# Start-up phase: first loads split over two DMA queues, TensorE warm-up transposes, and layer-0 up-projection stores deferred into the V projection

A Trainium2 kernel in Tile, reviewed for correctness before it was run.

## The reference

~~~python
import jax, jax.numpy as jnp
from jax import lax
import numpy as np
D_MODEL = 1024
BATCH = 1
SEQ = 512
DEPTH = 2
PLE_DIM = 256
N_MIXERS = 2
N_FOX_LAYERS = (DEPTH + 1) // 2
N_DIL_LAYERS = DEPTH // 2
FOX_HEADS = 16
FOX_HEAD_DIM = D_MODEL // FOX_HEADS
FOX_WIDTH = FOX_HEADS * FOX_HEAD_DIM
FOX_IN = 4 * FOX_WIDTH + FOX_HEADS
QUERY_BLOCK = 128
FORGET_BIAS_CENTER = 2.0
DIL_PATTERN = ((128, 1), (512, 4), (2048, 16))
DIL_GROUPS = len(DIL_PATTERN)
DIL_HEADS_PER_GROUP = 8
DIL_HEAD_DIM = D_MODEL // DIL_HEADS_PER_GROUP
DIL_HEADS = DIL_GROUPS * DIL_HEADS_PER_GROUP
DIL_QKV = DIL_HEADS * DIL_HEAD_DIM
DIL_WIDTH = DIL_HEADS_PER_GROUP * DIL_HEAD_DIM
DIL_IN = 3 * DIL_QKV + DIL_WIDTH
ALIBI_MAX_EXP = 8.0
RMS_EPS = 1e-6
kernel_name = "fox_dilated_hybrid_trunk"
def rms_norm(x, g):
    xf = x.astype(jnp.float32)
    y = xf * lax.rsqrt(jnp.mean(xf * xf, axis=-1, keepdims=True) + RMS_EPS)
    return (y * g.astype(jnp.float32)).astype(x.dtype)
def alibi_slopes(n):
    return 2.0 ** (-ALIBI_MAX_EXP * jnp.arange(1, n + 1, dtype=jnp.float32) / n)
def fox_mixer(h, w_in, b_f, w_out):
    B, S, _ = h.shape
    proj = h @ w_in
    q = proj[..., :FOX_WIDTH].reshape(B, S, FOX_HEADS, FOX_HEAD_DIM)
    k = proj[..., FOX_WIDTH:2 * FOX_WIDTH].reshape(B, S, FOX_HEADS, FOX_HEAD_DIM)
    v = proj[..., 2 * FOX_WIDTH:3 * FOX_WIDTH].reshape(B, S, FOX_HEADS, FOX_HEAD_DIM)
    z = proj[..., 3 * FOX_WIDTH:4 * FOX_WIDTH]
    f_logit = proj[..., 4 * FOX_WIDTH:]
    log_f = jax.nn.log_sigmoid((f_logit + b_f).astype(jnp.float32))
    c = jnp.cumsum(log_f, axis=1)
    nb = S // QUERY_BLOCK
    qb = q.reshape(B, nb, QUERY_BLOCK, FOX_HEADS, FOX_HEAD_DIM).transpose(1, 0, 2, 3, 4)
    cqb = c.reshape(B, nb, QUERY_BLOCK, FOX_HEADS).transpose(1, 0, 3, 2)
    qpos = jnp.arange(S).reshape(nb, QUERY_BLOCK)
    kpos = jnp.arange(S)
    ck = c.transpose(0, 2, 1)
    scale = FOX_HEAD_DIM ** -0.5
    def block(args):
        qi, ci, pi = args
        s = jnp.einsum('bqhd,bkhd->bhqk', qi, k).astype(jnp.float32) * scale
        s = s + ci[..., None] - ck[:, :, None, :]
        s = jnp.where((kpos[None, :] <= pi[:, None])[None, None], s, -jnp.inf)
        pr = jax.nn.softmax(s, axis=-1)
        return jnp.einsum('bhqk,bkhd->bqhd', pr.astype(v.dtype), v)
    o = lax.map(block, (qb, cqb, qpos))
    o = o.transpose(1, 0, 2, 3, 4).reshape(B, S, FOX_WIDTH)
    return (o * jax.nn.silu(z)) @ w_out
def dilated_window_attention(q, k, v, slopes, window, dilation):
    B, S, Hg, hd = q.shape
    L = S // dilation
    nW = window // dilation
    nb = -(-L // nW)
    Lp = nb * nW
    Bd = B * dilation
    def to_blocks(t):
        t = t.reshape(B, L, dilation, Hg, hd).transpose(0, 2, 1, 3, 4).reshape(Bd, L, Hg, hd)
        t = jnp.pad(t, ((0, 0), (0, Lp - L), (0, 0), (0, 0)))
        return t.reshape(Bd, nb, nW, Hg, hd)
    def with_prev(t):
        prev = jnp.pad(t, ((0, 0), (1, 0), (0, 0), (0, 0), (0, 0)))[:, :-1]
        return jnp.concatenate([prev, t], axis=2)
    qb = to_blocks(q)
    kk = with_prev(to_blocks(k))
    vv = with_prev(to_blocks(v))
    i = jnp.arange(nW)[:, None]
    j = jnp.arange(2 * nW)[None, :]
    dist = nW + i - j
    key_pos = (jnp.arange(nb)[:, None, None] - 1) * nW + j[None]
    valid = (dist >= 0)[None] & (dist <= nW)[None] & (key_pos >= 0)
    bias = -slopes.astype(jnp.float32)[:, None, None] * (dist * dilation).astype(jnp.float32)
    scale = hd ** -0.5
    s = jnp.einsum('znqhd,znkhd->znhqk', qb, kk).astype(jnp.float32) * scale + bias[None, None]
    s = jnp.where(valid[None, :, None], s, -jnp.inf)
    lse = jax.nn.logsumexp(s, axis=-1, keepdims=True)
    pr = jnp.exp(s - lse)
    o = jnp.einsum('znhqk,znkhd->znqhd', pr.astype(v.dtype), vv)
    o = o.reshape(Bd, Lp, Hg, hd)[:, :L]
    o = o.reshape(B, dilation, L, Hg, hd).transpose(0, 2, 1, 3, 4).reshape(B, S, Hg, hd)
    lse = lse[..., 0].transpose(0, 1, 3, 2).reshape(Bd, Lp, Hg)[:, :L]
    lse = lse.reshape(B, dilation, L, Hg).transpose(0, 2, 1, 3).reshape(B, S, Hg)
    return o, lse
def dilated_mixer(h, w_in, w_out):
    B, S, _ = h.shape
    proj = h @ w_in
    shp = (B, S, DIL_GROUPS, DIL_HEADS_PER_GROUP, DIL_HEAD_DIM)
    q = proj[..., :DIL_QKV].reshape(shp)
    k = proj[..., DIL_QKV:2 * DIL_QKV].reshape(shp)
    v = proj[..., 2 * DIL_QKV:3 * DIL_QKV].reshape(shp)
    z = proj[..., 3 * DIL_QKV:]
    slopes = alibi_slopes(DIL_HEADS).reshape(DIL_GROUPS, DIL_HEADS_PER_GROUP)
    outs, lses = [], []
    for g, (window, dilation) in enumerate(DIL_PATTERN):
        o, l = dilated_window_attention(q[:, :, g], k[:, :, g], v[:, :, g], slopes[g], window, dilation)
        outs.append(o)
        lses.append(l)
    wts = jax.nn.softmax(jnp.stack(lses), axis=0)
    o = jnp.sum(wts[..., None] * jnp.stack(outs).astype(jnp.float32), axis=0)
    o = o.astype(h.dtype).reshape(B, S, DIL_WIDTH)
    return (o * jax.nn.silu(z)) @ w_out
def setup_inputs(seed: int = 0) -> dict:
    key = jax.random.key(seed)
    ks = jax.random.split(key, 14)
    f32 = jnp.float32
    nrm = lambda k, shape, fan_in: jax.random.normal(k, shape, f32) * fan_in ** -0.5
    return {
        "x": jax.random.normal(ks[0], (BATCH, SEQ, D_MODEL), f32),
        "p": jax.random.normal(ks[1], (DEPTH, BATCH, SEQ, PLE_DIM), f32),
        "fox_norm": 1.0 + 0.02 * jax.random.normal(ks[2], (N_FOX_LAYERS, D_MODEL), f32),
        "fox_w_in": nrm(ks[3], (N_FOX_LAYERS, D_MODEL, FOX_IN), D_MODEL),
        "fox_b_f": FORGET_BIAS_CENTER + 0.5 * jax.random.normal(ks[4], (N_FOX_LAYERS, FOX_HEADS), f32),
        "fox_w_out": nrm(ks[5], (N_FOX_LAYERS, FOX_WIDTH, D_MODEL), FOX_WIDTH),
        "dil_norm": 1.0 + 0.02 * jax.random.normal(ks[6], (N_DIL_LAYERS, D_MODEL), f32),
        "dil_w_in": nrm(ks[7], (N_DIL_LAYERS, D_MODEL, DIL_IN), D_MODEL),
        "dil_w_out": nrm(ks[8], (N_DIL_LAYERS, DIL_WIDTH, D_MODEL), DIL_WIDTH),
        "ple_w_up": nrm(ks[9], (DEPTH, PLE_DIM, D_MODEL), PLE_DIM),
        "ple_w_gate": nrm(ks[10], (DEPTH, D_MODEL, D_MODEL), D_MODEL),
        "final_norm": 1.0 + 0.02 * jax.random.normal(ks[11], (D_MODEL,), f32),
    }
def reference(x, p, fox_norm, fox_w_in, fox_b_f, fox_w_out, dil_norm, dil_w_in, dil_w_out,
              ple_w_up, ple_w_gate, final_norm):
    h = x
    for i in range(DEPTH):
        j = i // N_MIXERS
        if i % N_MIXERS == 0:
            h = h + fox_mixer(rms_norm(h, fox_norm[j]), fox_w_in[j], fox_b_f[j], fox_w_out[j])
        else:
            h = h + dilated_mixer(rms_norm(h, dil_norm[j]), dil_w_in[j], dil_w_out[j])
        h = h + (p[i] @ ple_w_up[i]) * jax.nn.sigmoid(h @ ple_w_gate[i])
    return rms_norm(h, final_norm)
_drawn_inputs = setup_inputs
def setup_inputs(seed=0):
    import zlib
    import numpy as np
    out = dict(_drawn_inputs(seed))
    spreads = {}
    factors = {'fox_norm': 7.237, 'dil_norm': 8.0, 'final_norm': 2.831}
    for name, (base, spread) in spreads.items():
        noise = np.random.default_rng([zlib.crc32(name.encode()), seed]).standard_normal(out[name].shape)
        drawn = base * np.exp(spread * noise) if base else spread * noise
        out[name] = __import__('jax').numpy.asarray(drawn.astype(out[name].dtype))
    for name, factor in factors.items():
        out[name] = (out[name] * factor).astype(out[name].dtype)
    return out
~~~

## The kernel before

This version passed the check below.

Parts that the change does not touch are left out, as marked.

~~~python
from collections import deque
from contextlib import ExitStack
import concourse.bass as bass
import concourse.tile as tile
from concourse import mybir
from concourse._compat import with_exitstack
F32 = mybir.dt.float32
F32R = mybir.dt.float32r
I32 = mybir.dt.int32
AF = mybir.ActivationFunctionType
OP = mybir.AluOpType
PS = bass.MemoryType.PSUM
P, T, D, KT, NB = 128, 512, 1024, 8, 4
C = 512
BIG = 1e30
EPS = 1e-6
def f32(ap):
    return ap.bitcast(F32)
@with_exitstack
def trunk_kernel(ctx, tc, x, p, fox_norm, fox_w_in, fox_b_f, fox_w_out, dil_norm, dil_w_in,
                 dil_w_out, ple_w_up, ple_w_gate, final_norm, out):
    nc = tc.nc
    PE, ACT, DVE, POOL, SP = nc.tensor, nc.scalar, nc.vector, nc.gpsimd, nc.sync
    base = ctx.enter_context(tc.tile_pool(name="base", bufs=1))
    ps = ctx.enter_context(tc.tile_pool(name="ps", bufs=1, space=PS))
    dram = ctx.enter_context(tc.tile_pool(name="dram", bufs=1, space=bass.MemoryType.DRAM))
    uid = [0]
    def nm(s):
        uid[0] += 1
        return f"{s}_{uid[0]}"
    def bank(i):
        return ps.tile([P, 512], F32, tag=f"bank{i}", bufs=1, name=nm("ps"))
    class Stream:
        RAW, SPLIT, AHEAD, EARLY = 3, 5, 3, 1
        def __init__(self):
            self.items, self.raw, self.parts = [], {}, {}
            self.nd = self.ns = self.nu = 0
        def add(self, w, k0, nk, c0, cw, pad=0):
            self.items.append((w, k0, nk, c0, cw, pad))
            return len(self.items) - 1
        def _load(self, i):
            w, k0, nk, c0, cw, pad = self.items[i]
            t = base.tile([P, nk, pad or cw], F32, tag="wraw", bufs=self.RAW, name=nm("wraw"))
            if pad:
                POOL.memset(t, 0.0)
            src = w[k0 * P:(k0 + nk) * P, c0:c0 + cw].rearrange("(k p) c -> p k c", p=P)
            if i == 0:
                for k in range(nk):
                    self.before[k]()
                    SP.dma_start(t[:, k, :], src[:, k, :])
            else:
                SP.dma_start(t[:, :, :cw], src)
            self.raw[i] = t
        def _split(self, i):
            self._part(i, slice(None))
            self.raw.pop(i)
        def _part(self, i, k):
            t = self.raw[i]
            if i not in self.parts:
                self.parts[i] = tuple(base.tile(list(t.shape), F32R, tag=n, bufs=self.SPLIT, name=nm(n))
                                      for n in ("whi", "wlo"))
            hi, lo = self.parts[i]
            ACT.activation(hi[:, k], t[:, k], AF.Copy)
            DVE.tensor_tensor(lo[:, k], t[:, k], f32(hi)[:, k], OP.subtract)
        def first(self, k):
            self._part(0, slice(k, k + 1))
            if k == 1:
                self.raw.pop(0)
                self.ns = 1
        def pair(self, ia, ib, pool):
            assert ia == self.nu and ib == ia + 1
            self.nu += 2
            self.prefetch(ib + 1)
            ra, rb = self.raw.pop(ia), self.raw.pop(ib)
            self.ns = max(self.ns, ib + 1)
            self.prefetch(ib + 2)
            def split(src, n):
                hi = base.tile([P, KT, P], F32R, tag="whi", bufs=self.SPLIT, name=nm("whi"))
                lo = base.tile([P, KT, P], F32R, tag="wlo", bufs=self.SPLIT, name=nm("wlo"))
                ACT.activation(hi[:, :n], src, AF.Copy)
                DVE.tensor_tensor(lo[:, :n], src, f32(hi[:, :n]), OP.subtract)
                return [(hi[:, i:i + 4], lo[:, i:i + 4]) for i in range(0, n, 4)]
            a11, a12 = split(ra, KT)
            s1, s2 = (pool.tile([P, KT, P], F32, tag=f"ws{i}", bufs=1, name=nm("ws")) for i in range(2))
            DVE.tensor_tensor(s1[:, :4], rb[:, :4], rb[:, 4:], OP.add)
            DVE.tensor_tensor(s1[:, 4:], s1[:, :4], ra[:, :4], OP.subtract)
            q1, q2 = split(s1, KT)
            DVE.tensor_tensor(s2[:, :4], ra[:, :4], rb[:, :4], OP.subtract)
            DVE.tensor_tensor(s2[:, 4:], ra[:, 4:], s1[:, 4:], OP.subtract)
            q3, q4 = split(s2, KT)
            a22, = split(rb[:, 4:], 4)
            return a11, a12, a22, q1, q2, q3, q4
        def quad(self, i0, pool):
            assert i0 == self.nu
            self.nu += 4
            self.ns = max(self.ns, i0 + 4)
            self.prefetch(i0 + 3)
            a21, a11, a22 = (self.raw.pop(i) for i in range(i0, i0 + 3))
            def split(src):
                hi = base.tile([P, 4, 256], F32R, tag="whi", bufs=self.SPLIT, name=nm("whi"))
                lo = base.tile([P, 4, 256], F32R, tag="wlo", bufs=self.SPLIT, name=nm("wlo"))
                ACT.activation(hi, src, AF.Copy)
                DVE.tensor_tensor(lo, src, f32(hi), OP.subtract)
                return hi, lo
            def temp(i):
                return pool.tile([P, 4, 256], F32, tag=f"ws{i}", bufs=1, name=nm("ws"))
# ... lines 107 to 113 left out
            DVE.tensor_tensor(s3, a11, a21, OP.subtract)
            self.prefetch(i0 + 5)
            yield split(s3)
            a12 = self.raw.pop(i0 + 3)
            yield split(a12)
            yield split(a22)
            self.prefetch(i0 + 6)
            DVE.tensor_tensor(s2, a12, s2, OP.subtract)
            self.prefetch(i0 + 7)
            yield split(s2)
        def prefetch(self, n):
            while self.nd < min(n, len(self.items)):
                self._load(self.nd)
                self.nd += 1
        def get(self, i):
# ... lines 129 to 131 left out
            while self.ns < min(e, len(self.items)) and self.ns not in paired:
                self.prefetch(self.ns + 1)
                self._split(self.ns)
                self.ns += 1
            self.prefetch(i + 1 + self.AHEAD)
            return self.parts.pop(i)
    ws = Stream()
    paired = set()
    fw, dw = fox_w_in[0], dil_w_in[0]
    def tok_granules(w, c0, nk=KT):
        return [ws.add(w, k, 2, c0, 512) for k in range(0, nk, 2)]
    def feat_granule(w, c0):
        return ws.add(w, 0, KT, c0, P)
    g_up0 = [ws.add(ple_w_up[0], 0, 2, c * 512, 512) for c in range(2)]
    g_v = [tok_granules(fw, 2048)]
    g_f = ws.add(fw, 0, KT, 4096, 16, pad=P)
    g_v.append(tok_granules(fw, 2560))
    g_q, g_k, g_z = [], [], []
    for i in range(8):
        g_q.append(feat_granule(fw, i * P))
        g_k.append(feat_granule(fw, 1024 + i * P))
        g_z.append(feat_granule(fw, 3072 + i * P))
    g_fo = [tok_granules(fox_w_out[0], c * 512) for c in range(2)]
    g_g0 = [tok_granules(ple_w_gate[0], c * 512) for c in range(2)]
    g_up1 = [ws.add(ple_w_up[1], 0, 2, c * 512, 512) for c in range(2)]
    QUADS = ((0, 2), (1, 1), (1, 2))
    g_dv, g_dq, g_dk, g_dz = {}, {}, {}, {}
    z_after = {0: (0, 1), 2: (2, 3), 4: (4, 5), 7: (6, 7)}
    for hf in range(2):
        for g in range(3):
            c0 = 6144 + g * 1024 + hf * 512
            if (hf, g) in QUADS:
                g_dv[hf, g] = [ws.add(dw, k, 4, c0 + c, 256) for k, c in ((0, 256), (0, 0), (4, 256), (4, 0))]
                paired.update(g_dv[hf, g])
            else:
                g_dv[hf, g] = tok_granules(dw, c0)
        for j in range(4 * hf, 4 * hf + 4):
# ... lines 169 to 178 left out
    class Side:
        def __init__(self):
            self.q, self.t, self.gens = deque(), 0, deque()
        def push(self, fn, lag=0):
            self.q.append((self.t + lag, fn))
        def tick(self, n=1.0):
            self.t += 1
# ... lines 186 to 200 left out
    def drive(main, steps=1, at={}):
        for i, _ in enumerate(main):
            side.tick()
            step(steps if isinstance(steps, int) else steps[i])
            if i in at:
                at[i]()
# ... lines 207 to 209 left out
    tok = [0, 1, 2, 3]
    def token_rows(act, granules, lhs, evac, group=1, nk=KT, halves=False):
        tiles = [None] * NB
        assert not halves or group >= len(granules)
        ng = len(granules)
        for g0 in range(0, ng, group):
            parts = {}
            for b in range(NB):
                if tiles[b] is None:
                    tiles[b] = bank(tok[b])
                end = g0 + group >= ng
                cols = ((0, 256), (256, 512)) if halves and b == NB - 1 and end else ((0, 512),)
                for c0, c1 in cols:
                    for gi in range(g0, min(g0 + group, ng)):
                        if gi not in parts:
                            parts[gi] = ws.get(granules[gi])
                        wh, wl = parts[gi]
                        if gi == 0 and c0 > 0:
                            tiles[b] = rotate(tr)
                        o = tiles[b][:, c0:c1]
                        for kk in range(2):
                            k = 2 * gi + kk
                            xh, xl = lhs(act[0], k, b), lhs(act[1], k, b)
                            first, last = k == 0, k == nk - 1
                            PE.matmul(o, xh, wh[:, kk, c0:c1], start=first, stop=False)
                            PE.matmul(o, xh, wl[:, kk, c0:c1], start=False, stop=False)
                            PE.matmul(o, xl, wh[:, kk, c0:c1], start=False, stop=last)
                        if gi == ng - 1:
                            if len(cols) > 1:
                                evac(b, o, c0, c1)
                            else:
                                evac(b, o)
                        yield
# ... lines 243 to 247 left out
    def rotate(banks):
        banks.append(banks.pop(0))
        return bank(banks[-1])
    def feature_rows(act, granule, evac):
        wh, wl = ws.get(granule)
        t = rotate(mm)
        for k in range(KT):
            xh, xl = act[0][:, k, :], act[1][:, k, :]
            PE.matmul(t, wh[:, k, :], xh, start=(k == 0), stop=False)
            PE.matmul(t, wh[:, k, :], xl, start=False, stop=False)
            PE.matmul(t, wl[:, k, :], xh, start=False, stop=(k == KT - 1))
            if k % 2 == 1:
                if k == KT - 1:
                    evac(t)
                yield
    def pair_rows(xb, ia, ib, pool, dst_a, dst_b):
        a11, a12, a22, s1, s2, s3, s4 = ws.pair(ia, ib, pool)
        b1, b2, b3, b4 = (rotate(mm)[:, :256] for _ in range(4))
        p1, u2, u4 = (pool.tile([P, 256], F32, tag=f"sum{i}", bufs=1, name=nm("sum")) for i in range(3))
        def product(o, a, b, first, last):
            for k in range(4):
                ah, al, bh, bl = a[0][:, k, :], a[1][:, k, :], b[0][:, k, :], b[1][:, k, :]
                PE.matmul(o, ah, bh, start=(first and k == 0), stop=False, skip_group_check=not first)
                PE.matmul(o, ah, bl, start=False, stop=False, skip_group_check=not first)
                PE.matmul(o, al, bh, start=False, stop=(last and k == 3), skip_group_check=not first)
        def add(dst, bank_, other):
            d, v = dst
            last["sum"] = DVE.tensor_tensor(d, v(bank_), v(other), OP.add)
        plain = lambda t: t
        product(b1, a11, xb["11"], True, True)
        ACT.activation(p1, b1, AF.Copy)
# ... lines 279 to 297 left out
        yield
    def quad_rows(xb, i0, pool, temps, v):
        combos = ws.quad(i0, pool)
        ready = deque()
        b1, b2, b3, b4 = (rotate(mm) for _ in range(4))
# ... lines 303 to 307 left out
        def product(o, n, first):
            while len(ready) < 5:
                c = next(combos, None)
                if c is None:
                    break
                ready.append(c)
            wh, wl = ready.popleft()
            for r in range(2):
                oo = o[:, r * 256:(r + 1) * 256]
                for k in range(4):
                    xh, xl = (a[:, k, r * P:(r + 1) * P] for a in xb[n])
                    PE.matmul(oo, xh, wh[:, k, :], start=first and r == 0 and k == 0, stop=False,
                              skip_group_check=True)
                    PE.matmul(oo, xh, wl[:, k, :], start=False, stop=False, skip_group_check=True)
                    PE.matmul(oo, xl, wh[:, k, :], start=False, stop=(k == 3), skip_group_check=True)
        product(b1, "11", True)
        ACT.activation(p1, b1, AF.Copy)
# ... lines 325 to 342 left out
        yield
    last = {}
    def split_out(hi, lo, src):
        last["act"] = ACT.activation(hi, src, AF.Copy)
        DVE.tensor_tensor(lo, src, f32(hi), OP.subtract)
    ident = base.tile([P, P], F32, name="ident")
    def consts():
        POOL.memset(ident, 0.0)
        POOL.affine_select(out=ident, in_=ident, compare_op=OP.not_equal, fill=1.0, base=0,
                           pattern=[[-1, P]], channel_multiplier=1)
    def act_pair(name):
        hi = base.tile([P, KT, T], F32R, tag="acthi", bufs=2, name=nm(name))
        lo = base.tile([P, KT, T], F32R, tag="actlo", bufs=2, name=nm(name))
        return hi, lo
    def transpose_to(act, k0, b, src):
        t = rotate(tr)
        for i in range(4):
            PE.transpose(t[:, i * P:(i + 1) * P], src[:, i * P:(i + 1) * P], ident)
        tv = t.rearrange("p (k n) -> p k n", k=4)
        split_out(act[0][:, k0:k0 + 4, b * P:(b + 1) * P],
                  act[1][:, k0:k0 + 4, b * P:(b + 1) * P], tv)
    def load_gain(g, pool, name):
        t = pool.tile([P, D], F32, tag="gain", bufs=1, name=nm(name))
        SP.dma_start(t, bass.AP(tensor=g.tensor, offset=g.offset, ap=[[0, P], [1, D]]))
        return t
    def rstd_of(pool, ss):
        w = pool.tile([P, 5], F32, tag="rstd", bufs=4, name=nm("rstd"))
        ms, xh, y, t, part = (w[:, i:i + 1] for i in range(5))
        n = ss.shape[1]
        DVE.tensor_scalar(ms if n == 2 else part, ss[:, 0:1], ss[:, 1:2], EPS, OP.add, OP.add)
        if n == 3:
            DVE.tensor_tensor(ms, part, ss[:, 2:3], OP.add)
        DVE.tensor_scalar(y.bitcast(I32), ms.bitcast(I32), -0.5, 1597463007.0, OP.mult, OP.add)
        DVE.tensor_scalar(xh, ms, -0.5, None, OP.mult)
        for _ in range(3):
            DVE.scalar_tensor_tensor(t, y, xh, y, OP.mult, OP.mult)
            DVE.scalar_tensor_tensor(y, t, 1.5, y, OP.add, OP.mult)
        return y
    def square_sum(pool, src, acc):
        j = pool.tile([P, 512], F32, tag="junk", bufs=1, name=nm("junk"))
        ACT.activation(j[:, :src.shape[1]], src, AF.Square, scale=D ** -0.5, accum_out=acc)
    fox = ExitStack()
    vp = fox.enter_context(tc.tile_pool(name="foxv", bufs=1))
    xnT = act_pair("xnT")
    up_dram = [[dram.tile([P, D], F32, name=f"up{l}_dram{b}") for b in range(NB)] for l in range(2)]
    h_dram = [dram.tile([P, D], F32, name=f"h_dram{b}") for b in range(NB)]
    def load_p(L, pool):
        pin = pool.tile([P, NB, 256], F32, tag="pin", bufs=1, name=nm("pin"))
        SP.dma_start(pin, p[L, 0].rearrange("(p b) c -> p b c", p=P))
        return pin
    def p_columns(pool, pin, then=lambda k: None):
        pT = [pool.tile([P, 2, T], F32R, tag=f"pT{i}", bufs=1, name=nm("pT")) for i in range(2)]
        for k in range(2):
            t = rotate(tr)
            for b in range(NB):
                PE.transpose(t[:, b * P:(b + 1) * P], pin[:, b, k * P:(k + 1) * P], ident)
            split_out(pT[0][:, k, :], pT[1][:, k, :], t)
            then(k)
        return pT
    def up_rows(L, pool, pT, granules):
        for c in range(2):
            def evac(b, t):
                u = pool.tile([P, 512], F32, tag="upo", bufs=3, name=nm("upo"))
                ACT.activation(u, t, AF.Copy, scale=0.5)
                SP.dma_start(up_dram[L][b][:, c * 512:(c + 1) * 512], u)
            yield from token_rows(pT, [granules[c]], blk, evac, nk=2)
    with tc.tile_pool(name="start", bufs=1) as sp:
        consts()
        pin = sp.tile([P, NB, 256], F32, tag="pin", bufs=1, name=nm("pin"))
        def load_p0(k):
            SP.dma_start(pin[:, :, k * P:(k + 1) * P],
                         p[0, 0, :, k * P:(k + 1) * P].rearrange("(p b) c -> p b c", p=P))
        ws.before = [lambda: load_p0(0), lambda: load_p0(1)]
        ws.prefetch(1)
        x_in = base.tile([P, NB, D], F32, tag="qkh", bufs=1, name="x_in")
        xs = [x_in[:, b, :] for b in range(NB)]
        def load_x(b):
            SP.dma_start(xs[b], x[0, b * P:(b + 1) * P, :])
        load_x(0)
        ws.prefetch(2)
        load_x(1)
        gain = load_gain(fox_norm, sp, "gain")
        load_x(2)
        load_x(3)
        ACT.preload_act_table_set("natural_log_exp_and_others")
        def start_block(b):
            ss = sp.tile([P, 2], F32, tag="ss", bufs=2, name=nm("ss"))
            for c in range(2):
                square_sum(sp, xs[b][:, c * 512:(c + 1) * 512], ss[:, c:c + 1])
            rstd = rstd_of(sp, ss)
            xn = sp.tile([P, D], F32, tag="xn", bufs=2, name=nm("xn"))
            DVE.scalar_tensor_tensor(xn, xs[b], rstd, gain, OP.mult, OP.mult)
            for c in range(2):
                side.push(lambda c=c: transpose_to(xnT, 4 * c, b, xn[:, c * 512:(c + 1) * 512]), 1)
        vs = vp.tile([P, NB, 16, 2, 64], F32R, name="vs")
        def v_evac(c):
            def f(b, t):
                hs = slice(8 * c, 8 * c + 8)
                split_out(vs[:, b, hs, 0, :], vs[:, b, hs, 1, :], t.rearrange("p (h d) -> p h d", d=64))
            return f
        pT0 = p_columns(sp, pin, ws.first)
        with tc.issue_after(last["act"].ins):
            for n, _ in enumerate(up_rows(0, sp, pT0, g_up0)):
                side.tick()
                if n in (4, 7):
                    start_block((n - 4) // 3)
            side.flush()
        for n, _ in enumerate(token_rows(xnT, g_v[0], blk, v_evac(0), group=4)):
            side.tick()
            if n in (1, 4):
                start_block(2 + (n - 1) // 3)
    fp = fox.enter_context(tc.tile_pool(name="fox", bufs=1))
    wide = fp.tile([P, 512], F32, name="wide")
    DVE.memset(wide, 0.0)
    POOL.affine_select(out=wide[:, 384:512], in_=wide[:, 384:512], compare_op=OP.is_ge, fill=BIG,
                       base=0, pattern=[[-1, P]], channel_multiplier=1)
    qk = base.tile([P, 8, T], F32R, tag="qkh", bufs=1, name="qk")
    q1, q2, k1, k2 = ([qk[:, 2 * n + s, :] for s in range(2)] for n in range(4))
    for s in range(2):
        o = 64 * (1 - s)
        DVE.memset(f32(q2[s])[o:o + 64], 0.0)
        DVE.memset(f32(q2[s])[o:o + 2], 1.0)
        DVE.memset(f32(k2[s])[o:o + 64], 0.0)
    PTN = 1408
    pth, ptl = (fp.tile([P, PTN], F32R, name=n) for n in ("pth", "ptl"))
    DVE.memset(f32(pth)[:, 896:1024], 0.0)
    DVE.memset(f32(ptl)[:, 896:1024], 0.0)
    bf = fp.tile([16, 1], F32, name="bf")
    ACT.dma_start(bf, fox_b_f.rearrange("o h -> h o"))
    cc = fp.tile([P, T], F32R, name="cc")
    def f_evac(t):
        with tc.tile_pool(name="gate", bufs=1) as gp:
            u, e, w, l = (gp.tile([16, T], F32, name=nm("f")) for _ in range(4))
            ACT.activation(u, t[:16], AF.Identity, bias=bf)
            DVE.tensor_tensor(u, t[32:48], u, OP.add)
            DVE.scalar_tensor_tensor(e, u, -1.0, u, OP.mult, OP.max)
            ACT.activation(e, e, AF.Exp, scale=-1.0)
            DVE.tensor_scalar(w, e, 1.0, None, OP.add)
            ACT.activation(l, w, AF.Ln)
            DVE.scalar_tensor_tensor(e, w, 1.0, e, OP.subtract, OP.subtract)
            ACT.activation(w, l, AF.Exp, scale=-1.0)
            DVE.tensor_tensor(e, e, w, OP.mult)
            DVE.tensor_tensor(l, l, e, OP.subtract)
            DVE.scalar_tensor_tensor(l, u, 0.0, l, OP.min, OP.subtract)
            DVE.tensor_tensor_scan(u, l, l, 0.0, OP.add, OP.bypass)
            ACT.activation(cc[:16], u, AF.Copy)
            DVE.tensor_tensor(cc[64:80], u, f32(cc[:16]), OP.subtract)
            ACT.preload_act_table_set("exp_and_others")
    def f_rows():
        wh, wl = ws.get(g_f)
        DVE.tensor_copy(wh[:, :, 32:48], f32(wl)[:, :, :16])
        t = rotate(mm)
        for k in range(KT):
            PE.matmul(t, wh[:, k, :], xnT[0][:, k, :], start=(k == 0), stop=False)
            PE.matmul(t, wh[:, k, :], xnT[1][:, k, :], start=False, stop=(k == KT - 1))
            if k % 2:
                if k == KT - 1:
# ... lines 500 to 526 left out
    def fox_scores(st):
# ... lines 528 to 532 left out
        for s in range(2):
            pt = fp.tile([P, 1280], F32, tag="prob", bufs=2, name=nm("prob"))
            w = fp.tile([P, 12], F32, tag="fstat", bufs=4, name=nm("fstat"))
            st["p"].append(pt)
            off = 0
            for b in range(NB):
                n = (b + 1) * P
                t = bank(2 + b % 2)
                nn = max(n, 256)
                PE.matmul(t[:, :nn], q1[s][:, b * P:(b + 1) * P], k1[s][:, :nn], start=True, stop=False)
                PE.matmul(t[:, :nn], q2[s][:, b * P:(b + 1) * P], k2[s][:, :nn], start=False, stop=True)
                DVE.tensor_tensor_reduce(out=pt[:, off:off + n], in0=t[:, :n], in1=wide[:, 512 - n:],
                                         scale=1.0, scalar=3e38, op0=OP.add, op1=OP.min,
# ... lines 546 to 548 left out
                while len(late) > 1:
                    late.popleft()()
                late.append(lambda w=w, b=b, pr=pt[:, off:off + n]: normalize(w, b, pr))
                off += n
                if b > 0:
# ... lines 554 to 557 left out
    PTO = (0, 512, 1152, 896)
    held = deque()
    def fox_values(i, st, sz):
        oz = fp.tile([P, T], F32, tag="oz", bufs=1, name=nm("oz"))
        ozr = fp.tile([P, T], F32, tag="ozr", bufs=1, name=nm("ozr"))
        def turn(s, grp, o):
            t = rotate(tr)
            n = 0
            for kb in grp:
                for qb in range(kb, NB):
                    c = qb * (qb + 1) // 2 * P + kb * P
                    PE.transpose(t[:, n:n + P], st["p"][s][:, c:c + P], ident)
                    n += P
            return lambda: split_out(pth[:, o:o + n], ptl[:, o:o + n], t[:, :n])
        def value(s):
            ot = bank(6 + s)
            for kb in range(NB):
                q0 = min(kb, 2) * P
                n = T - q0
                o = PTO[kb]
                v = vs[:, kb, 2 * i + s].rearrange("p a d -> p (a d)")
                PE.matmul(ot[:, q0:], v, pth[:, o:o + n], start=(kb == 0), stop=False)
                PE.matmul(ot[:, q0:], v, ptl[:, o:o + n], start=False, stop=(kb == NB - 1))
            low = fp.tile([64, T], F32, tag="olow", bufs=1, name=nm("olow"))
            ACT.activation(low, ot[64:128], AF.Copy)
# ... lines 583 to 601 left out
        for _ in range(1):
            yield
        held.append(lambda: value(1))
    def release():
        while held:
# ... lines 607 to 611 left out
    for i in range(8):
# ... lines 613 to 617 left out
        sz = fp.tile([P, T], F32, tag="sz", bufs=2, name=nm("sz"))
        chain.extend((fox_scores(st), fox_values(i, st, sz)))
        drive(feature_rows(xnT, g_z[i], silu2_evac(sz)), (1 if i else 0, 1, 2, 1))
    chain.append(last_value())
    HT = 6
    def mid_layer(L, act, g_out, g_gate, resid, prev, g_next, done, halves=False, ready=None):
        env = {}
        def open_h():
            h = env["h"] = base.tile([P, NB, D], F32, tag="qkh", bufs=1, name=nm("h"))
            for b in range(NB):
                POOL.dma_start(h[:, b, :], resid(b))
        def open_mid():
            finish()
            prev.close()
            mp = env["pool"] = mid.enter_context(tc.tile_pool(name=f"mid{L}", bufs=1))
            env["up"] = mp.tile([P, NB, D], F32, name=nm("up"))
            env["hT"] = act_pair("hT")
            env["ss"] = mp.tile([P, NB, 3], F32, name=nm("ss"))
        def load_up():
            env["gain"] = load_gain(g_next, env["pool"], "gain")
            for b in range(NB):
                POOL.dma_start(env["up"][:, b, :], up_dram[L][b])
        def out_evac(c):
            def f(b, t):
                if "pool" not in env:
                    open_mid()
                h = env["h"][:, b, c * 512:(c + 1) * 512]
                DVE.tensor_tensor(h, t, h, OP.add)
                side.push(lambda: transpose_to(env["hT"], 4 * c, b, h), 2)
            return f
        drive(token_rows(act, g_out[0], blk, out_evac(0)), [1] * 11 + [100] + [1] * 4,
              at={HT: open_h, 11: ready or (lambda: None)})
        drive(token_rows(act, g_out[1], blk, out_evac(1)), at={3: load_up})
        mp, h, up, hT, ss = (env[n] for n in ("pool", "h", "up", "hT", "ss"))
        def gate_evac(c):
            def f(b, t, c0=0, c1=512):
                s = slice(c * 512 + c0, c * 512 + c1)
                th = mp.tile([P, 512], F32, tag="th", bufs=3, name=nm("th"))[:, :c1 - c0]
# ... lines 656 to 660 left out
                if halves and c == 0:
                    DVE.tensor_tensor(up[:, b, s], h[:, b, s], env["gain"][:, s], OP.mult)
                if s.stop == D:
                    done(b, mp, h, ss[:, b, :n + 1], env["gain"], up[:, b, :])
                elif halves and c == 1:
                    DVE.tensor_tensor(up[:, b, s], h[:, b, s], env["gain"][:, s], OP.mult)
            return f
        pin = load_p(1, mp) if L == 0 else None
        drive(token_rows(hT, g_gate[0], blk, gate_evac(0)))
        if L == 0:
            env["pT"] = p_columns(mp, pin)
        drive(token_rows(hT, g_gate[1], blk, gate_evac(1), group=4, halves=halves))
        return mp, env.get("pT")
    xn2T = []
    def to_dil(b, mp, h, ss, gain, hg):
        if b == 0:
            xn2T.append(act_pair("xn2T"))
        SP.dma_start(h_dram[b], h[:, b, :])
        rstd = rstd_of(mp, ss)
        xn = mp.tile([P, D], F32, tag="xn", bufs=2, name=nm("xn"))
        DVE.scalar_tensor_tensor(xn, h[:, b, :], rstd, gain, OP.mult, OP.mult)
        for c in range(2):
            side.push(lambda c=c: transpose_to(xn2T[0], 4 * c, b, xn[:, c * 512:(c + 1) * 512]), 10)
    mid = ExitStack()
    mp, pT1 = mid_layer(0, ozT, g_fo, g_g0, lambda b: rows(x[0])[b], fox, dil_norm, to_dil)
    drive(up_rows(1, mp, pT1, g_up1))
    side.flush()
    mid.close()
    dil = ExitStack()
    dp = dil.enter_context(tc.tile_pool(name="dil", bufs=1))
    xT = xn2T[0]
    d0, d1, d2 = (dp.tile([P, n], F32, name=f"dist{i}") for i, n in enumerate((256, P, P)))
# ... lines 693 to 707 left out
    qk = base.tile([P, 8, T], F32, tag="qkh", bufs=1, name="qk2")
    slope = lambda g, j: 2.0 ** (-8.0 * (g * 8 + j + 1) / 24)
    scale = 128 ** -0.5
    xb = {f"{i + 1}{h + 1}": [a[:, 4 * i:4 * i + 4, 256 * h:256 * h + 256] for a in xT]
# ... lines 712 to 715 left out
    def by_block(d):
        return lambda h: (d.rearrange("p (b r i) -> p r b i", b=4, r=4)[:, 2 * h:2 * h + 2],
                          lambda t: t.rearrange("p (r b i) -> p r b i", r=2, b=4))
    def by_residue(d):
        return lambda h: (d[:, 256 * h:256 * h + 256], lambda t: t)
    def combine_x():
        xf = dp.tile([P, 4, 4, 256], F32, tag="ozf", bufs=1, name="xf")
# ... lines 723 to 731 left out
    def dil_scores(j, st):
        bias0 = dp.tile([P, 256], F32, tag="bias0", bufs=1, name=nm("bias0"))
        bias1 = dp.tile([P, 256], F32, tag="bias1", bufs=1, name=nm("bias1"))
# ... lines 735 to 737 left out
        p0 = dp.tile([P, NB, 256], F32, tag="p0", bufs=1, name=nm("p0"))
        p1 = dp.tile([P, NB, 256], F32, tag="p1", bufs=1, name=nm("p1"))
        own = dp.tile([P, 8, 2], F32, tag="own", bufs=2, name=nm("own"))
        oth = dp.tile([P, 8, 2], F32, tag="oth", bufs=2, name=nm("oth"))
        st.update(p0=p0, p1=p1, own=own, oth=oth)
        q, k = st["q"], st["k"]
        for h in range(2):
            t = bank((3, 5 if j == 7 else 6)[h])
            for b in (2 * h, 2 * h + 1):
                c0 = P if b == 0 else 0
                o = (b % 2) * 256
                PE.matmul(t[:, o + c0:o + 256], q[0][:, b * P:(b + 1) * P],
                          k[0][:, max(b - 1, 0) * P:(b + 1) * P], start=True, stop=True)
            for b in (2 * h, 2 * h + 1):
                c0 = P if b == 0 else 0
                o = (b % 2) * 256
                DVE.tensor_tensor_reduce(out=p0[:, b, c0:], in0=t[:, o + c0:o + 256], in1=bias0[:, c0:],
# ... lines 755 to 759 left out
        for h in range(2):
            t = bank((3, 5 if j == 7 else 6)[h])
            for r in (2 * h, 2 * h + 1):
                for g in (1, 2):
                    o = (r % 2) * 256 + (g - 1) * P
                    PE.matmul(t[:, o:o + P], q[g][:, r, :], k[g][:, r, :], start=True, stop=True)
            for r in (2 * h, 2 * h + 1):
                o = (r % 2) * 256
# ... lines 768 to 773 left out
        da = dram.tile([P, 4, 2], F32, tag="sta", bufs=2, name=nm("sta"))
        db = dram.tile([P, 4, 2], F32, tag="stb", bufs=2, name=nm("stb"))
        for d, c in ((da, 0), (db, 4)):
            for n in range(4):
                SP.dma_start(d.rearrange("(m i) n s -> i m n s", m=4)[:, :, n, :],
                             own[32 * n:32 * n + 32, c:c + 4, :])
        SP.dma_start(oth[:, 4:8, :], da)
        SP.dma_start(oth[:, 0:4, :], db)
    LAG = 4
    def dil_values(j, st):
# ... lines 784 to 787 left out
        w = dp.tile([P, 4, 8], F32, tag="alpha", bufs=2, name=nm("alpha"))
# ... lines 789 to 797 left out
        for b in range(NB):
            c0 = P if b == 0 else 0
            DVE.tensor_scalar(p0[:, b, c0:], p0[:, b, c0:], w[:, 0, b:b + 1], None, OP.mult)
            ACT.activation(p1[:, b, :], p1[:, b, :], AF.Copy, scale=w[:, 0, 4 + b:5 + b])
            if b % 1 == 1 - 1 and b < NB - 1:
                yield
        for _ in range(1 if j < 7 else 4):
            yield
        pt0 = dp.tile([P, 7, P], F32, tag="pt0", bufs=1, name=nm("pt0"))
        pt1 = dp.tile([P, 8, P], F32, tag="pt1", bufs=1, name=nm("pt1"))
        for pp, pt, lo in ((p0, pt0, 1), (p1, pt1, 0)):
            for h in range(2):
                t = rotate(tr)
                first = lo if h == 0 else 0
                for n in range(first, 4):
                    m = 4 * h + n
                    PE.transpose(t[:, n * P:(n + 1) * P], pp[:, m // 2, (m % 2) * P:(m % 2 + 1) * P], ident)
                src = t[:, first * P:].rearrange("p (n q) -> p n q", q=P)
                if h == 0 or pp is p1:
                    ACT.activation(pt[:, 4 * h + first - lo:4 * h + 4 - lo, :], src, AF.Copy)
                else:
                    DVE.tensor_copy(pt[:, 4 * h + first - lo:4 * h + 4 - lo, :], src)
# ... lines 820 to 841 left out
    def gate_rows(ja, jb):
        z = [dp.tile([P, T], F32, tag="sz", bufs=2, name=nm("sz")) for _ in range(2)]
# ... lines 844 to 855 left out
    def to_blocks(v):
        d = dram.tile([NB, P, 512], F32, tag="vd", bufs=2, name=nm("vd"))
# ... lines 858 to 863 left out
    for hf in range(2):
        v = [dp.tile([P, NB, 512], F32, tag=f"v{g}", bufs=1, name=nm("v"))
             for g in range(3)]
        for g in range(3):
# ... lines 868 to 872 left out
            if hf == 0 and g == QUADS[0][1]:
                combine_x()
                ozf = dp.tile([P, 8, T], F32, tag="ozf", bufs=1, name="ozf")
# ... lines 876 to 900 left out
    def to_out(b, mp, h, ss, gain, hg):
        rstd = rstd_of(mp, ss)
        o = mp.tile([P, D], F32, tag="o", bufs=2, name=nm("o"))
# ... lines 904 to 925 left out
_INS = ['x', 'p', 'fox_norm', 'fox_w_in', 'fox_b_f', 'fox_w_out', 'dil_norm', 'dil_w_in', 'dil_w_out',
        'ple_w_up', 'ple_w_gate', 'final_norm']
_OUTS = [((1, 512, 1024), 'float32')]
def kernel(**inputs):
# ... lines 930 to 936 left out
    for name in _INS:
        a = _np.ascontiguousarray(inputs[name])
        arrays[f"in_{name}_dram"] = a
        args.append(nc.dram_tensor(f"in_{name}_dram", a.shape, _mybir.dt.from_np(a.dtype), kind="ExternalInput").ap())
    for i, (shape, dtype) in enumerate(_OUTS):
        dt = _mybir.dt.from_np(_np.dtype(dtype))
        args.append(nc.dram_tensor(f"out_{i}_dram", shape, dt, kind="ExternalOutput").ap())
# ... lines 944 to 949 left out
~~~

## The change

The change shortens the start of the kernel. The first weight granule is issued from the ACT queue while `p` arrives as one SP transfer, and 18 identity transposes into an idle PSUM bank keep TensorE active before real data lands. The eight layer-0 up-projection stores no longer sit among the input loads. They are collected in `stores`, held in eight `upo` buffers, and issued one per step during the second half of the `g_v[0]` loop of the V projection.

~~~diff
--- before.py
+++ after.py
@@ -45,10 +45,9 @@
                 POOL.memset(t, 0.0)
             src = w[k0 * P:(k0 + nk) * P, c0:c0 + cw].rearrange("(k p) c -> p k c", p=P)
             if i == 0:
                 for k in range(nk):
-                    self.before[k]()
-                    SP.dma_start(t[:, k, :], src[:, k, :])
+                    ACT.dma_start(t[:, k, :], src[:, k, :])
             else:
                 SP.dma_start(t[:, :, :cw], src)
             self.raw[i] = t
         def _split(self, i):
@@ -401,28 +400,32 @@
         return pT
     def up_rows(L, pool, pT, granules):
         for c in range(2):
             def evac(b, t):
-                u = pool.tile([P, 512], F32, tag="upo", bufs=3, name=nm("upo"))
+                u = pool.tile([P, 512], F32, tag="upo", bufs=(8, 3)[L], name=nm("upo"))
                 ACT.activation(u, t, AF.Copy, scale=0.5)
-                SP.dma_start(up_dram[L][b][:, c * 512:(c + 1) * 512], u)
+                store = lambda: SP.dma_start(up_dram[L][b][:, c * 512:(c + 1) * 512], u)
+                if L == 0:
+                    stores.append(store)
+                else:
+                    store()
             yield from token_rows(pT, [granules[c]], blk, evac, nk=2)
+    stores = []
     with tc.tile_pool(name="start", bufs=1) as sp:
         consts()
-        pin = sp.tile([P, NB, 256], F32, tag="pin", bufs=1, name=nm("pin"))
-        def load_p0(k):
-            SP.dma_start(pin[:, :, k * P:(k + 1) * P],
-                         p[0, 0, :, k * P:(k + 1) * P].rearrange("(p b) c -> p b c", p=P))
-        ws.before = [lambda: load_p0(0), lambda: load_p0(1)]
+        pin = load_p(0, sp)
         ws.prefetch(1)
+        idle = bank(7)
+        for n in range(18):
+            PE.transpose(idle[:, n % 4 * P:(n % 4 + 1) * P], ident, ident)
+        ws.prefetch(2)
         x_in = base.tile([P, NB, D], F32, tag="qkh", bufs=1, name="x_in")
         xs = [x_in[:, b, :] for b in range(NB)]
         def load_x(b):
             SP.dma_start(xs[b], x[0, b * P:(b + 1) * P, :])
         load_x(0)
-        ws.prefetch(2)
+        gain = load_gain(fox_norm, sp, "gain")
         load_x(1)
-        gain = load_gain(fox_norm, sp, "gain")
         load_x(2)
         load_x(3)
         ACT.preload_act_table_set("natural_log_exp_and_others")
         def start_block(b):
@@ -450,8 +453,11 @@
         for n, _ in enumerate(token_rows(xnT, g_v[0], blk, v_evac(0), group=4)):
             side.tick()
             if n in (1, 4):
                 start_block(2 + (n - 1) // 3)
+            if n > 7:
+                with tc.issue_after(last["act"].ins):
+                    stores.pop(0)()
     fp = fox.enter_context(tc.tile_pool(name="fox", bufs=1))
     wide = fp.tile([P, 512], F32, name="wide")
     DVE.memset(wide, 0.0)
     POOL.affine_select(out=wide[:, 384:512], in_=wide[:, 384:512], compare_op=OP.is_ge, fill=BIG,
~~~

## The check

The check is the build for the chip, then a run in the instruction-level simulator with its race detector on. The run must end, and the outputs must be finite and agree with the reference within bounds. The ways it can end:

A. it passes
B. a data race: two accesses to the same memory (SBUF, PSUM or DRAM) that nothing orders, a PSUM bank conflict among them
C. a semaphore race: a wait that different increments can meet, or an increment or clear that is not ordered with a wait and can change what the wait sees
D. deadlock or hang: instructions wait on each other for ever, whether the build finds the cycle, the simulator stops, or the run times out
E. NaN or inf turns up in an output or on the way
F. wrong values: finite, but they differ from the reference by more than the check allows
G. a read of memory that was never written or still holds another tile's data, or an access out of bounds
H. the build refuses the kernel: no space, an operand or instruction that the hardware rules do not allow, or a check of the builder such as low-precision accumulation
I. the chip stops the program with an error

## The review, before the run

**Deferred stores (least trusted).** Formerly `evac` issued its store at once. Now it builds `store = lambda: SP.dma_start(up_dram[L][b][:, c * 512:(c + 1) * 512], u)` and, for layer 0, appends it to `stores`.
- `b` and `u` belong to one call of `evac`, so each closure keeps its own pair.
- `c` is the loop variable of the generator `up_rows`. `evac` and the lambda share that one cell, and nothing binds it as `lambda c=c:` does elsewhere in this file.

The stores run inside the later loop over `token_rows(xnT, g_v[0], ...)`. By then `up_rows(0, ...)` is exhausted and `c` is 1. All eight stores therefore address columns 512:1024:
- Pops 1 to 4 put the `c = 0` results of blocks 0 to 3 into the right half.
- Pops 5 to 8 overwrite that half with the `c = 1` results.
- Columns 0:512 of the four `up0_dram` tiles are written by nothing.

In `mid_layer(0, ...)`, `load_up` runs `POOL.dma_start(env["up"][:, b, :], up_dram[L][b])` over all 1024 columns. Half of that source was never written and holds the simulator's NaN fill. `up` is the up-projection factor of the layer-0 gate, on which `h` and then the output depend. Layer 1 calls `store()` immediately and is correct.

**Store count.** `up_rows` yields 4 blocks × 2 column halves, so 8 closures are queued. The V loop has 4 blocks × 4 granules = 16 yields. `if n > 7` pops on n = 8..15, which is 8 pops. None is left over, and all are traced before the `start` pool closes.

**`upo` slots.** There are 8 buffers for 8 tiles, all written before the first store, so there is no slot deadlock. Layer 1 keeps 3 buffers with immediate stores.

**Ordering of doubled stores.** Two stores now hit the same right half of each DRAM tile. Tile tracks that write-after-write, so it is not a race.

**`issue_after`.** The block traces only an SP DMA, while `last["act"]` is on ACT. At most the hint does nothing. Data order still comes from the dependency on `u`.

**SBUF space, per partition.**
- Base: `wraw` 12 KiB, `whi`/`wlo` 40, `acthi`/`actlo` 64, `qkh` 16 and `ident` 0.5 give 132.5 KiB.
- `vs` adds 32 KiB.
- Start pool: `pin` 4, `pT` 8, `upo` 16, `gain` 4, `xn` 8, `junk` 2 and small tiles give about 42.2 KiB.

The total is near 206.7 KiB. The Trainium skill's SBUF page leaves about 208 KiB on trn2 after the descriptor scratch. It is tight but fits, unless the omitted lines hold more.

**Warm-up transposes.** `idle = bank(7)` is one full bank, and `n % 4 * P` stays inside its 512 columns. `ident` is produced on POOL by `consts()` and tracked. The tile is never read. A later user of the `bank7` tag waits for its release, and no cycle follows.

**First granule.** `ACT.dma_start(t[:, k, :], src[:, k, :])` covers both k slices of granule 0. `ws.before` is gone together with its only user. `load_p(0, sp)` uses the same `(p b) c -> p b c` layout as the two half loads it replaces.

**Prefetch order.** `ws.prefetch(2)` only moves ahead of the `x` loads. Two raw tiles fit in three slots.

**Numerics.** No arithmetic changes apart from the missing half.

The program should build. The first bad event is a read of DRAM that was never written. The main uncertainty is whether the simulator reports that read itself or the NaN it carries downstream.

Chances: A 2%, B 1%, C 1%, D 1%, E 35%, F 3%, G 53%, H 3%, I 1%.

Forecast: G

## The result

The version produced NaN or inf.

~~~text
NonfiniteError: up0_dram0_69 has 65536 nan elements, 50%
~~~

## The repair

A later version passed the same check. Against the failing version:

~~~diff
--- before.py
+++ after.py
@@ -397,19 +397,19 @@
                 PE.transpose(t[:, b * P:(b + 1) * P], pin[:, b, k * P:(k + 1) * P], ident)
             split_out(pT[0][:, k, :], pT[1][:, k, :], t)
             then(k)
         return pT
     def up_rows(L, pool, pT, granules):
         for c in range(2):
             def evac(b, t):
                 u = pool.tile([P, 512], F32, tag="upo", bufs=(8, 3)[L], name=nm("upo"))
                 ACT.activation(u, t, AF.Copy, scale=0.5)
-                store = lambda: SP.dma_start(up_dram[L][b][:, c * 512:(c + 1) * 512], u)
+                store = lambda c=c: SP.dma_start(up_dram[L][b][:, c * 512:(c + 1) * 512], u)
                 if L == 0:
                     stores.append(store)
                 else:
                     store()
             yield from token_rows(pT, [granules[c]], blk, evac, nk=2)
     stores = []
     with tc.tile_pool(name="start", bufs=1) as sp:
         consts()
         pin = load_p(0, sp)
~~~

## Why

The fault is the deferred store in `up_rows`: `store = lambda: SP.dma_start(up_dram[L][b][:, c * 512:(c + 1) * 512], u)`. The names `b` and `u` are local to one call of `evac`, so every closure holds its own pair. The name `c` belongs to the generator `up_rows`, in its loop `for c in range(2):`. All the closures share that one variable and read it only when they are called.

The version before issued the DMA inside `evac`. There `c` still had the value of the column half being evacuated. For layer 0 the change appends the closure to `stores` instead.

The order of events follows from the code:

1. The loop over `up_rows(0, sp, pT0, g_up0)` runs to its end. With one granule per half, `token_rows` yields once per block, so there are 4 yields for `c = 0` and 4 for `c = 1`. Eight closures are queued, and `c` is left at 1.
2. The later loop over `token_rows(xnT, g_v[0], blk, v_evac(0), group=4)` has 16 yields. `if n > 7:` calls `stores.pop(0)()` on n = 8 to 15.
3. Each of the eight calls computes the slice with `c` equal to 1, which is columns 512:1024. The first four write the left-half results of blocks 0 to 3 there. The last four write the right-half results over them.
4. No other printed line writes columns 0:512 of the layer-0 `up_dram` tiles, so they keep the simulator's NaN fill.

The message fits to the element. `dram.tile([P, D], F32, name=f"up{l}_dram{b}")` has 128 × 1024 = 131072 elements. The unwritten half is 128 × 512 = 65536, which is the count and the 50% in `up0_dram0_69 has 65536 nan elements, 50%`. The tile named is layer 0, block 0.

The repair changes one line, to `lambda c=c:`. The default is evaluated when `evac` runs, inside the `yield from` for that half, so each closure keeps its own column half. All eight stores then go to distinct destinations and both halves of every tile are written. This is a cure, since the missing bytes are now produced and the check is not altered.

Everything else in the change is kept in the version that passed, and so is not the cause: the ACT-queue load of the first granule, `pin = load_p(0, sp)`, the 18 warm-up transposes, the eight `upo` buffers, the reordered prefetch and the `issue_after` block.

The evidence does not settle which instruction or moment triggered the report. The consumer in the code is `load_up`, with `POOL.dma_start(env["up"][:, b, :], up_dram[L][b])`, but the message names only the DRAM tile. The other three layer-0 tiles must be half unwritten by the same arithmetic, though the message does not list them.

## On a chip

Yes: on a chip the left half of the layer-0 up-projection would go to columns 512:1024 and be overwritten there, columns 0:512 would not be written, and `load_up` would bring whatever those DRAM bytes held into the gate product and so into `h`, giving wrong output unless those bytes happened to be right, and possibly no error. This rests on the code; nothing shown says what unwritten DRAM holds on a chip.

## The review in hindsight

The review found the fault and predicted its extent: "Columns 0:512 of the four `up0_dram` tiles are written by nothing." The deciding step was to separate the names local to `evac` from `c`, which is not, and then ask what value `c` has when the V loop makes the calls.

The letter was wrong: it forecast G, and the run reported E. The step that went astray is the label drawn from "The first bad event is a read of DRAM that was never written." The review held it likelier that such a read is reported as an uninitialised access. Earlier, under the deferred stores, it had said that the half "holds the simulator's NaN fill", and the tool reported exactly those NaN elements in the tile. The review did name this as its main uncertainty and gave E 35%. The kernel code alone could not settle how the simulator would label it.

## What to carry to other kernels

When an immediate call is turned into a closure that runs later, list every free name in it and ask what value each will have at the time of the call. A loop variable of the enclosing function or generator may by then hold a later value, often its last, unless its value is captured when the closure is made, for example by a default such as `c=c`. Then work out the destination slice of every deferred store and check that together they cover the buffer. Here the right number of stores was issued and half of each destination was still missed, and a NaN share of exactly 50% pointed to one missing half.
